# A change to a kernel

A Trainium2 kernel in raw Bass. Each change is traced through the code before it is run; then its result is given, and at the end why.

## The inputs

From the reference program:

~~~python
D_MODEL = 1024
BATCH = 1
SEQ = 512
DEPTH = 2
GRID_W = 64
CTX_LEN = 256
N_MIXERS = 3
N_MOD = 9
D_FF = 2816
EPS = 1e-6
N_FOURIER_GROUPS = 4
D_CONV = D_MODEL
CONV_K = 31
N_HEADS = 16
HEAD_DIM = D_MODEL // N_HEADS
WIN_R = 8
WIN_C = 16
Q_BLOCK_C = 16
K_BAND_C = 32
N_COL_BLOCKS = GRID_W // Q_BLOCK_C
NEG_INF = -1e30
N_LAYERS_A = len(range(0, DEPTH, N_MIXERS))
N_LAYERS_B = len(range(1, DEPTH, N_MIXERS))
N_LAYERS_C = len(range(2, DEPTH, N_MIXERS))
kernel_name = "hybrid_fnet_conformer_natten_prefix_dit"
_drawn_inputs = setup_inputs
def setup_inputs(seed: int = 0) -> dict:
    key = jax.random.key(seed)
    ks = jax.random.split(key, 24)
    D = D_MODEL
    def nrm(k, shape, s):
        return jax.random.normal(k, shape, jnp.float32) * s
    return {
        "x": nrm(ks[0], (BATCH, SEQ, D), 1.0),
        "c": nrm(ks[1], (BATCH, D), 1.0),
        "ctx": nrm(ks[2], (BATCH, CTX_LEN, D), 1.0),
        "c_ctx": nrm(ks[3], (D,), 1.0),
        "w_mod": nrm(ks[4], (DEPTH, D, N_MOD * D), 0.5 * D ** -0.5),
        "b_mod": nrm(ks[5], (DEPTH, N_MOD * D), 0.02),
        "w_ff_in": nrm(ks[6], (DEPTH, 2, D, 2 * D_FF), D ** -0.5),
        "w_ff_out": nrm(ks[7], (DEPTH, 2, D_FF, D), D_FF ** -0.5),
        "fnet_w_out": nrm(ks[8], (N_LAYERS_A, D, D), D ** -0.5),
        "fnet_b_out": nrm(ks[9], (N_LAYERS_A, D), 0.02),
        "conv_w_in": nrm(ks[10], (N_LAYERS_B, D, 2 * D_CONV), D ** -0.5),
        "conv_b_in": nrm(ks[11], (N_LAYERS_B, 2 * D_CONV), 0.02),
        "conv_w_dw": nrm(ks[12], (N_LAYERS_B, CONV_K, D_CONV), CONV_K ** -0.5),
        "conv_b_dw": nrm(ks[13], (N_LAYERS_B, D_CONV), 0.02),
        "conv_ln_g": 1.0 + nrm(ks[14], (N_LAYERS_B, D_CONV), 0.02),
        "conv_ln_b": nrm(ks[15], (N_LAYERS_B, D_CONV), 0.02),
        "conv_w_out": nrm(ks[16], (N_LAYERS_B, D_CONV, D), D_CONV ** -0.5),
        "conv_b_out": nrm(ks[17], (N_LAYERS_B, D), 0.02),
        "na_w_qkv": nrm(ks[18], (N_LAYERS_C, D, 3 * D), D ** -0.5),
        "na_q_gain": 1.0 + nrm(ks[19], (N_LAYERS_C, HEAD_DIM), 0.02),
        "na_k_gain": 1.0 + nrm(ks[20], (N_LAYERS_C, HEAD_DIM), 0.02),
        "na_rpb": nrm(ks[21], (N_LAYERS_C, N_HEADS, 2 * WIN_R - 1, 2 * WIN_C - 1), 0.1),
        "na_w_o": nrm(ks[22], (N_LAYERS_C, D, D), D ** -0.5),
    }
def setup_inputs(seed=0):
    import zlib
    import numpy as np
    out = dict(_drawn_inputs(seed))
    spreads = {}
    factors = {'fnet_b_out': 8.0,
     'conv_b_in': 8.0,
     'conv_b_dw': 8.0,
     'conv_ln_g': 8.0,
     'conv_ln_b': 8.0,
     'conv_b_out': 8.0}
    for name, (base, spread) in spreads.items():
        noise = np.random.default_rng([zlib.crc32(name.encode()), seed]).standard_normal(out[name].shape)
        drawn = base * np.exp(spread * noise) if base else spread * noise
        out[name] = __import__('jax').numpy.asarray(drawn.astype(out[name].dtype))
    for name, factor in factors.items():
        out[name] = (out[name] * factor).astype(out[name].dtype)
    return out
~~~

## The kernel

This version passes the check below. Parts that the changes do not touch are left out, as marked.

~~~python
from contextlib import ExitStack
import numpy as np
import concourse.bass as bass
from concourse import mybir
F32 = mybir.dt.float32
F32R = mybir.dt.float32r
ALU = mybir.AluOpType
ACT = mybir.ActivationFunctionType
P = 128
EPS = 1e-6
N_GROUPS = 4
def hybrid_backbone(nc, x, c, w_mod, b_mod, w_ff_in, w_ff_out, fnet_w_out, fnet_b_out, conv_w_in,
                    conv_b_in, conv_w_dw, conv_b_dw, conv_ln_g, conv_ln_b, conv_w_out, conv_b_out,
                    dft_pair, dft_tail, out):
    T = x.shape[1]
    D = x.shape[2]
    KD = D // P
    TC = T // P
    FF = w_ff_out.shape[2]
    NI = FF // (2 * P)
    TAPS = conv_w_dw.shape[1]
# ... lines 22 to 27 left out
    assert T == 512 and D == 1024 and FF == NI * 2 * P and NI % 2 == 1 and GW == 2 * P
    HEAD = 4
    ROWS = 2 * NMU
    HEAD_ROW = ROWS - HEAD
    FNET_UNITS = (NMU - HEAD - 2 - (NI - 1)) + HEAD
# ... lines 33 to 41 left out
    def before(ch, taps, less=0):
        return sum(len(t) - less for t in taps[:ch])
    TERMS = 4
    FFA, FNET, FFB, FFC, CONV, FFD = range(6)
    FF_PHASE = [FFA, FFB, FFC, FFD]
# ... lines 47 to 50 left out
    UP, DOWN, DOWN_LAST, FIRST = {}, {}, {}, {}
# ... lines 52 to 54 left out
    for ph, f in ((FFA, 0), (FNET, None), (FFB, 1), (FFC, 2), (CONV, None), (FFD, 3)):
        nxt = ph + 1
        if f is not None:
            place(x_, NI - 1), place(y_, NI - 1)
            UP[f] = FIRST[ph]
            DOWN[f] = place(z_, NI - 1)
            DOWN_LAST[f] = place(x_)
            x_, y_, z_ = y_, z_, x_
            if ph != FFD:
# ... lines 64 to 70 left out
            EXTRA_TAPS_BUF = z_
            CONV_UNITS = FIRST[ph] + [place((x_, y_, z_)[ch % 3]) for ch in range(2, KD)]
            WO_UNITS[ph] = [place(z_), place(x_), place(y_), place(z_)]
            FIRST[nxt] = [place(x_), place(y_)]
    PAIR = {FFA: 0, FNET: NI, FFB: NI + 3, FFC: 2 * NI + 3, CONV: 3 * NI + 3, FFD: 3 * NI + 9}
    TAIL = {FFA: 0, FNET: NI, FFB: NI + 1, FFC: 2 * NI + 1, FFD: 3 * NI + 1}
    HB = {"x": 0, FFA: KD}
    for prev, nxt, updates in ((FFA, FNET, NI), (FNET, FFB, 1), (FFB, FFC, NI), (FFC, CONV, NI), (CONV, FFD, 1)):
        HB[nxt] = HB[prev] + KD * updates
    NORM_H = [HB["x"], HB[FNET] - KD, HB[FNET], HB[FFC] - KD, HB[CONV] - KD, None, HB[CONV]]
    MOD_CALLS = [(0, 2, 0), (2, 4, HEAD), (4, NI + 3, HEAD + 2), (NI + 3, NMU + 2, NI + 5),
                 (NMU + 2, 2 * NMU - 4, NMU + HEAD), (2 * NMU - 4, 2 * NMU - 2, 2 * NMU - 2)]
    MOD_T_BANK = [0, 6, 0, 0, 0, 0]
    GATE_MOD = [3, 5, 6, 7]
# ... lines 85 to 90 stand in the diff
            return ctx.enter_context(nc.sbuf_tensor(name, shape, dt))
        def sem(name):
            return ctx.enter_context(nc.semaphore(name))
        h = sb("h", [P, KD, T])
        a_hi = sb("a_hi", [P, KD, T], F32R)
        a_lo = sb("a_lo", [P, KD, T], F32R)
        p_hi = sb("p_hi", [P, 2, 2, T], F32R)
        p_lo = sb("p_lo", [P, 2, 2, T], F32R)
        w_hi = [sb(f"w_hi{b}", [P, 16, P], F32R) for b in range(3)]
        w_lo = [sb(f"w_lo{b}", [P, 16, P], F32R) for b in range(3)]
        raw_pair = [sb(f"raw_pair{s}", [P, 16, 2, P]) for s in range(2)]
        raw_down = sb("raw_down", [P, 16, P])
        raw_mod = sb("raw_mod", [P, 2, 4, MU])
        mod_acc = sb("mod_acc", [P, MU])
        mod_acc_hi = sb("mod_acc_hi", [P, MU], F32R)
        mod_acc_lo = sb("mod_acc_lo", [P, MU], F32R)
        tmp_a = sb("tmp_a", [P, 2, T])
        tmp_b = sb("tmp_b", [P, 2, T])
        tmp_c = sb("tmp_c", [P, 2, T])
        sq_sum = sb("sq_sum", [P, T])
        u_pad = sb("u_pad", [P, 3, T + 2 * HALO])
        odd_tap_hi = sb("odd_tap_hi", [P, NE, P], F32R)
        odd_tap_lo = sb("odd_tap_lo", [P, NE, P], F32R)
        ident = sb("ident", [P, P])
# ... lines 115 to 124 left out
        half_gate = sb("half_gate", [P, 4, KD])
        mix_bias = sb("mix_bias", [P, 2, KD])
        tok_std = sb("tok_std", [P, TC])
        tok_rstd = sb("tok_rstd", [P, TC])
# ... lines 129 to 134 left out
        y_hi = p_hi[:].rearrange("p a b n -> p (a b) n")
        y_lo = p_lo[:].rearrange("p a b n -> p (a b) n")
        u_hi = p_hi[:].rearrange("p a b n -> p a (b n)")[:, :, 0:T + 2 * HALO]
        u_lo = p_lo[:].rearrange("p a b n -> p a (b n)")[:, :, 0:T + 2 * HALO]
        even_tap = [p[:].rearrange("p a b n -> p a (b n)")[:, :, 2 * T - NE // 2 * P:].rearrange(
            "p a (j n) -> p a j n", n=P) for p in (p_hi, p_lo)]
# ... lines 141 to 143 left out
        diag = tmp_b[:, 0].rearrange("p (t n) -> p t n", t=TC)
        x_rows = raw_mod[:].rearrange("p a b n -> p (a b n)").rearrange("p (t d) -> p t d", t=TC)
        out_rows = [raw_pair[s][:].rearrange("p a b n -> p (a b n)").rearrange("p (t d) -> p t d", t=TC)
# ... lines 147 to 151 left out
        ps = [ctx.enter_context(nc.psum_tensor(f"bank{b}", [P, 512], F32)) for b in range(8)]
        TOK_BANK, RSTD_BANK, MEAN_BANK, MOD_BANK = 4, 5, 6, 7
        HEAD_BANK = {2: 2, 3: 3}
        SEQ_BANKS = [(4, 6)] * (N_GROUPS - 1) + [(1, 2)]
# ... lines 156 to 162 left out
        s_out = sem("out_stored")
# ... lines 164 to 169 left out
        s_take = sem("chunk_for_h_ready")
        s_h = sem("h_chunk_updated")
        s_w_hi = [sem(f"w_hi_ready{b}") for b in range(3)]
        s_w = [sem(f"w_ready{b}") for b in range(3)]
# ... lines 174 to 187 left out
        s_p = sem("p_ready")
# ... lines 189 to 221 left out
        s_out_row = sem("out_rows_ready")
# ... lines 223 to 227 left out
        def tap_matrix(ch, j):
            extra = [len(t) - NE for t in PE_TAPS]
            if j < extra[ch]:
                n = sum(extra[:ch]) + j
                return w_hi[EXTRA_TAPS_BUF][:, n], w_lo[EXTRA_TAPS_BUF][:, n]
# ... lines 233 to 239 left out
        def _(sp):
            def load_pair(pair, cols0, cols1):
                dst = raw_pair[pair % 2][:].rearrange("p (s k) j n -> p s k (j n)", s=2)
                sp.dma_start(dst[:, 0], cols0).then_inc(s_pair_in[pair % 2], 16)
                sp.dma_start(dst[:, 1], cols1).then_inc(s_pair_in[pair % 2], 16)
            def ff_pair(f, i, pair):
                w = up_weights(f)
                load_pair(pair, w[:, :, bass.ds(i * 2 * P, 2 * P)], w[:, :, bass.ds(i * 2 * P + FF, 2 * P)])
# ... lines 248 to 253 left out
            def fourier_pair(pair):
                sp.dma_start(raw_pair[pair % 2][:].rearrange("p a j n -> p (a j n)"),
                             dft_pair).then_inc(s_pair_in[pair % 2], 32)
            def ff_down(f, i):
                sp.dma_start(raw_down[:].rearrange("p (j d) n -> p j (d n)", j=2),
                             down_weights(f)[:, bass.ds(i * 2, 2), :]).then_inc(s_down_in, 16)
            def mod_unit(layer, col):
                v = w_mod[layer].rearrange("(k p) n -> p k n", p=P)
                return [v[:, 4 * half:4 * half + 4, bass.ds(col, MU)] for half in range(2)]
            def mod_loads(unit, layer, col):
                for half, src in enumerate(mod_unit(layer, col)):
                    sp.wait_ge(s_mod_mac, unit * 8 - 24 + 4 * (half + 1))
                    sp.dma_start(raw_mod[:, half], src).then_inc(s_mod_in[half], 16)
            for t in range(TC):
                sp.dma_start(x_rows[:, t], x[0, t * P:(t + 1) * P, :]).then_inc(s_x_in, 16)
            def head_load(unit):
                for half, src in enumerate(mod_unit(0, unit * MU)):
                    sp.dma_start(head_rows[unit][:, 4 * half:4 * half + 4], src).then_inc(
                        s_head_in[2 * unit + half], 16)
            head_load(0)
            head_load(2)
            sp.wait_ge(s_h, KD)
            head_load(3)
            sp.wait_ge(s_mod_mac, KD)
            head_load(1)
            sp.wait_ge(s_head_sum, 1)
            ff_pair(0, 0, 0)
            sp.wait_ge(s_head_sum, 2)
            for half, src in enumerate(mod_unit(0, HEAD * MU)):
                sp.dma_start(raw_mod[:, half], src).then_inc(s_mod_in[half], 16)
            sp.wait_ge(s_mod_mac, 2 * KD)
            ff_pair(0, 1, 1)
            def converted(unit):
                sp.wait_ge(s_w[unit[0]], unit[1] + 1)
            def ff_step(f, i, unit, layer, col, load_up):
                if load_up is not None:
                    sp.wait_ge(s_w[UP[f][1][0]], i + (UP[f][1][1] + 1))
                    load_up()
                if not isinstance(i, int) or i > 0:
                    sp.wait_ge(s_w[DOWN[f][0]], i + DOWN[f][1])
                elif f == 3:
                    sp.wait_ge(s_pool_tap, before(KD, POOL_TAPS, 1))
                elif f > 0:
                    converted((None, TABLE_TAIL, DOWN_LAST[1])[f])
                ff_down(f, i)
                if unit is not None:
                    mod_loads(unit, layer, col)
            def feed_forward(f, next_pairs):
                first = PAIR[FF_PHASE[f]]
                u0 = FF_UNIT0[f]
                if u0 is not None:
# ... lines 305 to 311 left out
                with sp.Fori(0, (NI - 3) // 2) as r:
# ... lines 313 to 319 left out
                for n, i in enumerate((NI - 2, NI - 1)):
# ... lines 321 to 328 left out
            converted(DOWN_LAST[0])
            sp.dma_start(raw_down[:].rearrange("p a n -> p (a n)"), dft_tail).then_inc(s_down_in, 16)
# ... lines 331 to 333 left out
            base = HEAD + 2 + NI - 1
# ... lines 335 to 347 left out
            feed_forward(1, [lambda: ff_pair(2, 0, PAIR[FFC]), lambda: ff_pair(2, 1, PAIR[FFC] + 1)])
            feed_forward(2, [lambda: conv_pair(0, PAIR[CONV]), lambda: conv_pair(1, PAIR[CONV] + 1)])
            def conv_converted(ch):
                converted(CONV_UNITS[ch])
            for j in (2, 3):
                conv_converted(2 * j - 4)
                conv_converted(2 * j - 3)
                conv_pair(j, PAIR[CONV] + j)
            for q in range(2):
                conv_converted(2 * q + 4)
                conv_converted(2 * q + 5)
                wo_pair(conv_w_out, q, PAIR[CONV] + 4 + q)
            for q in range(2):
                converted(WO_UNITS[CONV][2 * q])
# ... lines 362 to 372 stand in the diff
            pool.memset(ident[:], 0.0).then_inc(s_const, 1)
            pool.memset(ones[:], 1.0).then_inc(s_const, 1)
            pool.memset(mean_w[:], 1.0 / D).then_inc(s_const, 1)
            pool.memset(eps_col[:], EPS).then_inc(s_const, 1)
            pool.memset(u_pad[:], 0.0).then_inc(s_const, 1)
            pool.memset(ones_r[:].bitcast(F32), 1.0).then_inc(s_const, 1)
            pool.memset(mod_rows[:], 0.0).then_inc(s_const, 1)
            pool.wait_ge(s_const, 7)
            pool.affine_select(out=ident[:], in_=ident[:], compare_op=ALU.not_equal, fill=1.0, base=0,
                               pattern=[[-1, P]], channel_multiplier=1).then_inc(s_const, 1)
            adds = 0
            for ch in range(KD):
                acc = pool_acc[:, ch % 2]
                for j in range(len(POOL_TAPS[ch]) - 1):
                    term = before(ch, POOL_TAPS) + j + 1
                    pool.wait_ge(s_term, term + 1)
                    if j == 0:
                        if ch >= 2:
                            pool.wait_ge(s_tap, before(ch - 2, DVE_TAPS) + 2)
                        pool.tensor_tensor(acc, pool_term[:, (term - 1) % TERMS], pool_term[:, term % TERMS],
                                           ALU.add).then_inc(s_pool_tap, 1)
                    else:
                        pool.wait_ge(s_pool_tap, adds)
                        pool.tensor_tensor(acc, acc, pool_term[:, term % TERMS], ALU.add).then_inc(s_pool_tap, 1)
                    adds += 1
        @block.scalar
        def _(act):
            def pair_hi(unit, pair, j):
                b = unit[0]
                act.wait_ge(s_pair_in[pair % 2], 32 * (pair // 2 + 1))
                act.activation(w_hi[b][:], raw_pair[pair % 2][:, :, j, :], ACT.Copy).then_inc(s_w_hi[b], 1)
            def down_hi(b, loads):
                act.wait_ge(s_down_in, loads)
                act.activation(w_hi[b][:], raw_down[:], ACT.Copy).then_inc(s_w_hi[b], 1)
            def mod_hi(unit, sum_before=False):
# ... lines 408 to 410 left out
                act.activation(mod_acc_hi[:], mod_acc[:], ACT.Copy).then_inc(s_mod_hi, 1)
            def squares(n, src, order, after=()):
                act.activation(table_dummy[:], eps_col[:], ACT.Sqrt)
                for o, d in enumerate(order):
                    if n == 5:
                        act.wait_ge(s_center, o + 1)
                    else:
                        act.wait_ge(s_h, NORM_H[n] + o + 1)
# ... lines 419 to 425 left out
                act.activation(tok_std[:], ps[TOK_BANK][:, 0:TC], ACT.Sqrt, bias=eps_col[:],
# ... lines 427 to 443 left out
            def gated(f, i, ch, par):
                act.wait_ge(s_gu, i * 2 + (2 * NI * f + ch + 1))
                act.activation(tmp_a[:, ch], ps[2 * ch][:], ACT.Silu).then_inc(s_silu, 1)
                act.wait_ge(s_prod, i * 2 + (2 * NI * f + ch + 1))
                act.activation(p_hi[:, par, ch], tmp_b[:, ch], ACT.Copy).then_inc(s_p_hi, 1)
            def next_hi(f, i, ch, par):
# ... lines 450 to 452 left out
                act.activation(w_hi[b][:], raw_pair[pair % 2][:, :, ch, :], ACT.Copy).then_inc(s_w_hi[b], 1)
            def ff_step(f, i, par, unit, last_step, next_unit):
                if not isinstance(i, int) or i > 0:
                    act.wait_ge(s_take, i * KD + (HB[FF_PHASE[f]] - KD))
                    down_hi(DOWN[f][0], i * 16 + 16 * TAIL[FF_PHASE[f]])
                sum_first = isinstance(i, int) and i == 1
                if unit is not None and sum_first:
                    mod_hi(unit, sum_before=True)
                gated(f, i, 0, par)
                if last_step:
                    down_hi(DOWN_LAST[f][0], 16 * (TAIL[FF_PHASE[f]] + NI))
                else:
                    next_hi(f, i, 0, par)
                if unit is not None and not sum_first:
# ... lines 467 to 470 left out
                elif next_unit is not None:
                    pair_hi(next_unit[0], next_unit[1], 0)
            def feed_forward(f, next_unit):
                u0 = FF_UNIT0[f]
                act.activation(table_dummy[:], eps_col[:], ACT.Silu)
                if u0 is not None:
# ... lines 477 to 481 left out
                if u0 is not None:
                    mod_hi(u0 - 1, sum_before=True)
                def step(i, par):
                    ff_step(f, i, par, i + (u0 - 1) if f < 2 else None, isinstance(i, int) and i == NI - 1,
                            next_unit)
                step(1, 1)
                with act.Fori(0, (NI - 3) // 2) as r:
                    for odd in range(2):
                        step(r * 2 + (2 + odd), odd)
                step(NI - 1, 0)
# ... lines 492 to 507 left out
            def spectrum_hi(g):
                for t in range(TC):
                    act.wait_ge(s_spec, TC * g + t + 1)
                    if g > 0:
                        act.wait_ge(s_seq, TC * (g - 1) + t + 1)
                    act.activation(y_hi[:, t], ps[t][:], ACT.Copy).then_inc(s_y_hi, 1)
# ... lines 514 to 517 left out
            base = HEAD + 2 + NI - 1
            for g in range(N_GROUPS):
                if g + 1 < N_GROUPS:
                    spectrum_hi(g + 1)
                for cc in range(2):
                    act.wait_ge(s_seq, TC * (g + 1))
                    act.activation(a_hi[:, 2 * g + cc], ps[SEQ_BANKS[g][cc]][:], ACT.Copy).then_inc(s_f_hi, 1)
# ... lines 525 to 531 left out
            act.wait_ge(s_take, HB[FNET] + 2)
            pair_hi(WO_UNITS[FNET][3], PAIR[FNET] + 2, 1)
            mod_hi(base + N_GROUPS - 3, sum_before=True)
            act.wait_ge(s_take, HB[FNET] + 4)
# ... lines 536 to 543 left out
            def tap_matrices(ch, j):
# ... lines 545 to 548 left out
                act.activation(tap_hi, ident[:], ACT.Identity, scale=wdw[:, ch, tap:tap + 1])
                act.activation(tap_lo, ident[:], ACT.Identity,
# ... lines 551 to 559 left out
            for ch in range(KD):
# ... lines 561 to 563 left out
                act.activation(u_hi[:, ch % 2], u_pad[:, ch % 3], ACT.Copy).then_inc(s_u_hi, 1)
# ... lines 565 to 570 left out
                for j, tap in enumerate(POOL_TAPS[ch]):
# ... lines 572 to 576 left out
                    act.activation(pool_term[:, term % TERMS], u_pad[:, ch % 3, tap:tap + T], ACT.Identity,
# ... lines 578 to 580 left out
                        for m in range((j - begin) * per, min((j - begin + 1) * per, matrices)):
                            tap_matrices(ch + 1, m)
                    if j == products - 1 - (SIGMOID_EARLY if ch == KD - 2 else 0) and ch + 1 < KD:
                        sigmoid(ch + 1)
            units = WO_UNITS[CONV]
            for j in (1, 2, 0):
                if j == 0:
                    act.wait_ge(s_pe_tap, KD)
                pair_hi(units[j], PAIR[CONV] + 4 + j // 2, j % 2)
            squares(5, y_conv, IN_ORDER)
            modulated(5, ACT.Silu, vecs[:, LN_G:LN_G + KD], vecs[:, LN_B:LN_B + KD])
            act.wait_ge(s_take, HB[CONV] + 2)
            pair_hi(units[3], PAIR[CONV] + 5, 1)
            act.wait_ge(s_take, HB[CONV] + 4)
# ... lines 595 to 606 stand in the diff
                b, use = unit
                dve.wait_ge(s_w_hi[b], use + 1)
                dve.tensor_tensor(w_lo[b][:], raw_pair[pair % 2][:, :, j, :], w_hi[b][:].bitcast(F32),
                                  ALU.subtract).then_inc(s_w[b], 1)
            def down_lo(unit):
                b, use = unit
                dve.wait_ge(s_w_hi[b], use + 1)
                dve.tensor_tensor(w_lo[b][:], raw_down[:], w_hi[b][:].bitcast(F32),
                                  ALU.subtract).then_inc(s_w[b], 1)
            def mod_mac(unit, half_ready, rows):
                for k in range(KD):
                    if k % 4 == 0:
                        half_ready(k // 4)
                    if k == 0:
                        if isinstance(unit, int) and unit > 0:
                            dve.wait_ge(s_mod_split, unit)
                        dve.tensor_scalar(mod_acc[:], rows(k), silu_c[:, 0:1], None,
                                          ALU.mult).then_inc(s_mod_mac, 1)
                    else:
                        dve.wait_ge(s_mod_mac, unit * 8 + k)
                        dve.scalar_tensor_tensor(out=mod_acc[:], in0=rows(k), scalar=silu_c[:, k:k + 1],
                                                 in1=mod_acc[:], op0=ALU.mult,
                                                 op1=ALU.add).then_inc(s_mod_mac, 1)
# ... lines 630 to 633 left out
            def mod_half_ready(loads):
                def ready(half):
                    dve.wait_ge(s_mod_in[half], loads)
# ... lines 637 to 639 left out
            def mod_row(unit):
# ... lines 641 to 643 left out
                dve.scalar_tensor_tensor(out=mod_rows[:], in0=ps[MOD_BANK][0:ROWS, :],
                                         scalar=ident[0:ROWS, bass.ds(unit, 1)], in1=mod_rows[:],
                                         op0=ALU.mult, op1=ALU.add).then_inc(s_mod_row, 1)
# ... lines 647 to 651 left out
            def row_range_columns(call, row0, row1, unit0):
# ... lines 653 to 656 left out
                dve.tensor_tensor(cols[0], src, cols[1], ALU.add).then_inc(s_mod, 1)
# ... lines 658 to 660 left out
            def square_add(n, o):
                if o == 0:
                    return
                dve.wait_ge(s_sq, KD * n + o + 1)
                if o == 1:
                    dve.tensor_tensor(sq_sum[:], tmp_a[:, 0], tmp_a[:, 1], ALU.add).then_inc(s_sq_sum, 1)
                else:
                    dve.wait_ge(s_sq_sum, ADDS * n + o - 1)
                    dve.tensor_tensor(sq_sum[:], sq_sum[:], tmp_a[:, o % 2], ALU.add).then_inc(s_sq_sum, 1)
            def token_rstd(n):
# ... lines 671 to 673 left out
                for t in range(TC):
                    dve.tensor_scalar(diag[:, t], ident[:], tok_rstd[:, t:t + 1], None,
                                      ALU.mult).then_inc(s_diag, 1)
            def normed(n, src, after=()):
# ... lines 678 to 685 left out
                for k in range(KD):
                    if k >= 2:
                        dve.wait_ge(s_a_full, KD * n + k - 1)
                    dve.tensor_tensor(tmp_b[:, k % 2], src[:, k], ps[RSTD_BANK][:], ALU.mult).then_inc(s_t, 1)
                    if k >= 1:
                        lo(k - 1)
                lo(KD - 1)
            def gated(f, i, ch, par):
                dve.wait_ge(s_silu, i * 2 + (2 * NI * f + ch + 1))
                dve.tensor_tensor(tmp_b[:, ch], tmp_a[:, ch], ps[2 * ch + 1][:], ALU.mult).then_inc(s_prod, 1)
                dve.wait_ge(s_p_hi, i * 2 + (2 * NI * f + ch + 1))
                dve.tensor_tensor(p_lo[:, par, ch], tmp_b[:, ch], p_hi[:, par, ch].bitcast(F32),
                                  ALU.subtract).then_inc(s_p, 1)
            def flush(f, done, d):
# ... lines 700 to 705 stand in the diff
            def ff_step(f, i, par, unit, last_step, next_unit, after_down):
                down_lo((DOWN[f][0], i + (DOWN[f][1] - 1)))
                if after_down is not None:
                    after_down()
                if unit is not None:
                    mod_mac(unit, mod_half_ready(i * 16 + 16 * (FF_UNIT0[f] - HEAD + 2)), ring_rows)
                if unit is not None and after_down is not None:
                    mod_lo(unit)
                gated(f, i, 0, par)
                if last_step:
                    down_lo(DOWN_LAST[f])
                else:
                    next_lo(f, i, 0, par)
                if unit is not None and after_down is None:
                    mod_lo(unit)
                gated(f, i, 1, par)
                if unit is not None:
# ... lines 723 to 727 left out
                elif next_unit is not None:
                    pair_lo(next_unit[0], next_unit[1], 0)
            def feed_forward(f, n, next_unit):
                u0 = FF_UNIT0[f]
                if u0 is not None:
# ... lines 733 to 735 left out
                if u0 is not None:
# ... lines 737 to 739 left out
                if u0 is not None:
                    mod_row(u0 - 2)
                    mod_lo(u0 - 1)
                def gate_columns():
                    if u0 is not None:
                        mod_row(u0 - 1)
                    if f == 0:
                        mod_columns(1)
                    la, v = f // 2, 2 if f % 2 == 0 else 8
                    dve.wait_ge(s_mod, GATE_MOD[f])
                    dve.tensor_scalar(half_gate[:, f], mod[:, la, v * KD:(v + 1) * KD], 0.5, None,
                                      ALU.mult).then_inc(s_gate, 1)
                    dve.wait_ge(s_gate, f + 1)
                def step(i, par, last_step, after_down=None):
                    ff_step(f, i, par, i + (u0 - 1) if f < 2 else None, last_step, next_unit, after_down)
                step(1, 1, False, gate_columns)
                with dve.Fori(0, (NI - 3) // 2) as r:
# ... lines 757 to 768 stand in the diff
                    dve.scalar_tensor_tensor(out=h[:, d], in0=ps[o % 4][:],
                                             scalar=mod[:, layer, 5 * KD + d:5 * KD + d + 1], in1=h[:, d],
                                             op0=ALU.mult, op1=ALU.add).then_inc(s_h, 1)
                    if o >= 1:
                        square_add(n, o - 1)
                    for at, work in after:
                        if at == o:
                            work()
                    if unit is not None and o in (1, 3, 5):
                        m = unit - 4 + o // 2
                        mod_row(m)
                        mod_lo(m + 1)
                        if o < 5:
                            mod_mac(m + 2, mod_half_ready(16 * (m + 5 - HEAD)), ring_rows)
                if unit is not None:
                    mod_row(unit - 1)
                square_add(n, KD - 1)
            def add_mixer_bias(layer, col):
                dve.wait_ge(s_mod, (4, 6)[layer])
                dve.tensor_tensor(mix_bias[:, layer], mod[:, layer, 5 * KD:6 * KD], vecs[:, col:col + KD],
                                  ALU.mult).then_inc(s_bias, 1)
                dve.wait_ge(s_bias, (KD + 1) * layer + 1)
                for d in range(KD):
                    dve.tensor_scalar(h[:, d], h[:, d], mix_bias[:, layer, d:d + 1], None,
                                      ALU.add).then_inc(s_bias, 1)
                dve.wait_ge(s_bias, (KD + 1) * (layer + 1))
            for d in range(KD):
                dve.wait_ge(s_take, d + 1)
                dve.tensor_copy(h[:, d], ps[d % 4][:]).then_inc(s_h, 1)
                if d >= 1:
                    square_add(0, d - 1)
            square_add(0, KD - 1)
            def head_mac(unit):
                def ready(half):
                    dve.wait_ge(s_head_in[2 * unit + half], 16)
                mod_mac(unit, ready, lambda k: head_rows[unit][:, k])
            def head_row(unit):
# ... lines 806 to 810 left out
                dve.scalar_tensor_tensor(out=mod_rows[:], in0=ps[HEAD_BANK[unit]][0:ROWS, :],
                                         scalar=ident[0:ROWS, HEAD_ROW + unit:HEAD_ROW + unit + 1],
                                         in1=mod_rows[:], op0=ALU.mult, op1=ALU.add).then_inc(s_head_row, 1)
# ... lines 814 to 830 left out
            for v in range(NV):
                dve.tensor_scalar(bmv[:, :, v], bm[:, :, v], 1.0 if v % 3 == 1 else 0.0, None,
                                  ALU.add).then_inc(s_vec, 1)
# ... lines 834 to 840 left out
            def spectrum_lo(g):
                for t in range(TC):
                    dve.wait_ge(s_y_hi, TC * g + t + 1)
# ... lines 844 to 852 left out
            unit = HEAD + 2 + NI - 1
# ... lines 854 to 889 left out
            for ch in range(KD + 1):
                if ch < KD:
# ... lines 892 to 894 left out
                    dve.scalar_tensor_tensor(out=u_pad[:, ch % 3, HALO:HALO + T], in0=ps[2 * (ch % 2)][:],
                                             scalar=vecs[:, B_IN + ch:B_IN + ch + 1], in1=tmp_a[:, ch % 2],
                                             op0=ALU.add, op1=ALU.mult).then_inc(s_u, 1)
# ... lines 898 to 910 left out
                for j, tap in enumerate(DVE_TAPS[c1]):
                    src, w = u_pad[:, c1 % 3, tap:tap + T], wdw[:, c1, tap:tap + 1]
                    if j == 0 and apart:
                        dve.tensor_scalar(even, src, w, None, ALU.mult).then_inc(s_tap, 1)
# ... lines 915 to 925 left out
                    dve.scalar_tensor_tensor(out=dst, in0=src, scalar=w, in1=acc, op0=ALU.mult,
                                             op1=ALU.add).then_inc(s_tap, 1)
                dve.wait_ge(s_tap, taps + n_taps)
                if apart:
                    dve.tensor_tensor(y_conv[:, c1], y_conv[:, c1], even, ALU.add).then_inc(s_merge, 1)
                    dve.wait_ge(s_merge, c1 + 1)
                    dve.wait_ge(s_pe_tap, c1 + 1)
                dve.tensor_tensor(y_conv[:, c1], y_conv[:, c1], bank, ALU.add).then_inc(s_merge, 1)
                if c1 >= 1:
# ... lines 935 to 937 left out
                    dve.tensor_tensor(sq_sum[:], y_conv[:, 0] if c1 == 1 else sq_sum[:], y_conv[:, c1],
                                      ALU.add).then_inc(s_y_sum, 1)
            units = WO_UNITS[CONV]
            pair_lo(units[0], PAIR[CONV] + 4, 0)
            dve.wait_ge(s_mean, 1)
            for d in range(KD):
                dve.tensor_tensor(y_conv[:, d], y_conv[:, d], ps[MEAN_BANK][:],
                                  ALU.subtract).then_inc(s_center, 1)
                if d >= 1:
                    square_add(5, d - 1)
            square_add(5, KD - 1)
            token_rstd(5)
            normed(5, y_conv, [(3, lambda: pair_lo(units[1], PAIR[CONV] + 4, 1)),
                               (5, lambda: pair_lo(units[2], PAIR[CONV] + 5, 0))])
            project(6, 1, [(2, lambda: pair_lo(units[3], PAIR[CONV] + 5, 1)),
                           (5, lambda: pair_lo(FIRST[FFD][0], PAIR[FFD], 0))])
            pair_lo(FIRST[FFD][1], PAIR[FFD], 1)
# ... lines 955 to 967 stand in the diff
                pe.matmul(bank, wh, xh, start=start, stop=False, skip_group_check=True)
                pe.matmul(bank, wl, xh, start=False, stop=False, skip_group_check=True)
                return pe.matmul(bank, wh, xl, start=False, stop=stop, skip_group_check=True)
            def mod_sum(unit):
                pe.wait_ge(s_mod_split, unit + 1)
                pe.matmul(ps[MOD_BANK][0:ROWS, :], ones_r[:], mod_acc_hi[:], start=True, stop=False,
                          skip_group_check=True)
                pe.matmul(ps[MOD_BANK][0:ROWS, :], ones_r[:], mod_acc_lo[:], start=False, stop=True,
                          skip_group_check=True).then_inc(s_mod_sum, 1)
            def mod_transpose(call):
                pe.wait_ge(s_mod_row, MOD_CALLS[call][1])
                bank = ps[MOD_T_BANK[call]]
                for j in range(UC):
                    ins = pe.transpose(bank[:, j * ROWS:(j + 1) * ROWS], mod_rows[:, j * P:(j + 1) * P],
                                       ident[0:ROWS, 0:ROWS])
                ins.then_inc(s_mod_t, 1)
            def head_sum(unit):
                for half in range(2):
                    pe.wait_ge(s_head_in[2 * unit + half], 16)
                    for k in range(4 * half, 4 * half + 4):
                        ins = pe.matmul(ps[HEAD_BANK[unit]][0:ROWS, :], silu_c[:, k:k + 1].to_broadcast([P, ROWS]),
                                        head_rows[unit][:, k], start=k == 0, stop=k == KD - 1)
                ins.then_inc(s_head_sum, 1)
            def token_sums(n):
                pe.wait_ge(s_sq_sum, ADDS * (n + 1))
                for t in range(TC):
                    ins = pe.matmul(ps[TOK_BANK][:, t:t + 1], sq_sum[:, t * P:(t + 1) * P], ones[:, 0:1],
                                    start=True, stop=True, skip_group_check=True)
                ins.then_inc(s_tok, 1)
            def spread_rstd(n):
                for t in range(TC):
                    pe.wait_ge(s_diag, TC * n + t + 1)
                    ins = pe.matmul(ps[RSTD_BANK][:, t * P:(t + 1) * P], ones[:], diag[:, t], start=True,
                                    stop=True, skip_group_check=True)
                ins.then_inc(s_rb, 1)
            def in_chunk(b, banks, n, waits_a, done):
                for k in range(KD):
                    if waits_a:
                        pe.wait_ge(s_a_hi, KD * n + k + 1)
                    for s in range(2):
                        tile_hi, tile_lo = w_hi[b][:, s * KD + k], w_lo[b][:, s * KD + k]
# ... lines 1009 to 1014 left out
                    for s in range(2):
                        ins = pe.matmul(ps[banks + s][:], w_hi[b][:, s * KD + k], a_lo[:, k], start=False,
                                        stop=k == KD - 1, skip_group_check=True)
                ins.then_inc(done, 1)
            def up(f, i, ch, n, waits_a):
                b, use = UP[f][ch]
                pe.wait_ge(s_w[b], i + (use + 1))
                if not (isinstance(i, int) and i == 0):
                    pe.wait_ge(s_prod, i * 2 + (2 * NI * f + ch - 1))
                in_chunk(b, 2 * ch, n, waits_a, s_gu)
            def down(f, done, par, unit, last=False):
                b = DOWN_LAST[f][0] if last else DOWN[f][0]
                pe.wait_ge(s_w[b], DOWN_LAST[f][1] + 1 if last else done + (DOWN[f][1] + 1))
                pe.wait_ge(s_p, done * 2 + (2 * NI * f + 2))
                for d in range(KD):
                    if d >= 4:
                        pe.wait_ge(s_h, done * KD + (HB[FF_PHASE[f]] + d - 3))
                    else:
                        pe.wait_ge(s_h, done * KD + (HB[FF_PHASE[f]] + d - 3))
                    if d == 3 and unit is not None:
                        pe.wait_ge(s_mod_row, unit + 1)
                    for j in range(2):
                        ins = product(ps[4 + d % 4][:], w_hi[b][:, j * KD + d], w_lo[b][:, j * KD + d],
                                      p_hi[:, par, j], p_lo[:, par, j], j == 0, j == 1)
                    ins.then_inc(s_take, 1)
            def feed_forward(f, n):
# ... lines 1041 to 1043 left out
                if u0 is not None:
                    pe.wait_ge(s_mod_row, u0 - 2)
                    mod_sum(u0 - 2)
                def step(i, par, late_unit=False):
# ... lines 1048 to 1051 left out
                        if f == 0:
                            mod_transpose(1)
                    up(f, i, 1, n, False)
                    unit = None
                    if late_unit:
                        pe.wait_ge(s_mod_row, u0)
                    if f < 2:
                        unit = i + (u0 - 1)
                        if not late_unit:
                            pe.wait_ge(s_h, i * KD + (HB[FF_PHASE[f]] - KD))
                        mod_sum(unit)
                    down(f, i - 1, 1 - par, unit)
                step(1, 1, late_unit=u0 is not None)
                with pe.Fori(0, (NI - 3) // 2) as r:
# ... lines 1066 to 1071 stand in the diff
            def project(layer, uses, order_waits, n, unit=None):
                o = 0
                for j, (b, use) in enumerate(uses):
                    pe.wait_ge(s_w[b], use + 1)
                    for dd in range(2):
                        if o >= 4:
                            pe.wait_ge(s_h, NORM_H[n] + o - 3)
                        for k in range(KD):
                            if o == 0:
                                pe.wait_ge(*order_waits(k))
                            ins = product(ps[o % 4][:], w_hi[b][:, dd * KD + k], w_lo[b][:, dd * KD + k],
                                          a_hi[:, k], a_lo[:, k], k == 0, k == KD - 1)
                        ins.then_inc(s_take, 1)
                        o += 1
                    if unit is not None:
# ... lines 1087 to 1090 left out
            pe.transpose(ps[MOD_BANK][:, C_COL:C_COL + KD], vec_rows[C_COL:C_COL + KD],
                         ident[0:KD, 0:KD]).then_inc(s_c_t, 1)
            pe.wait_ge(s_x_in, 16 * TC)
            for d in range(KD):
                if d >= 4:
                    pe.wait_ge(s_h, d - 3)
                for t in range(TC):
                    ins = pe.transpose(ps[d % 4][:, t * P:(t + 1) * P], x_rows[:, t, d * P:(d + 1) * P], ident[:])
                ins.then_inc(s_take, 1)
            pe.wait_ge(s_silu_c, 1)
            pe.wait_ge(s_h, KD)
# ... lines 1102 to 1105 left out
            pe.transpose(ps[6][:, 0:64], vec_rows, ident[0:64, 0:64])
            V = NV * KD
            for la in range(2):
                pe.transpose(ps[6][:, 64 + la * V:64 + (la + 1) * V], bmod_rows[:, la], ident[0:V, 0:V])
            for k in range(KD):
                ins = pe.transpose(ps[6][:, 256 + 32 * k:256 + 32 * k + TAPS], wdw_rows[:, k],
                                   ident[0:TAPS, 0:TAPS])
            ins.then_inc(s_vec_t, 1)
# ... lines 1114 to 1122 left out
            base = HEAD + 2 + NI - 1
            unit = base
            b_chan, b_seq = FIRST[FNET][0][0], (FIRST[FNET][1][0], TABLE_TAIL[0])
            pe.wait_ge(s_w[b_chan], FIRST[FNET][0][1] + 1)
            th = [w[b_chan][:].rearrange("p (z k a) n -> p z k (a n)", z=2, k=2)[:, 0] for w in (w_hi, w_lo)]
            def channel_dft(g):
                for t in range(TC):
                    if g > 0:
                        pe.wait_ge(s_y, TC * (g - 1) + t + 1)
                    for k in range(2):
# ... lines 1133 to 1135 left out
                        tok = slice(t * P, (t + 1) * P)
                        ins = product(ps[t][:], a_hi[:, kk, tok], a_lo[:, kk, tok], th[0][:, k], th[1][:, k],
                                      k == 0, k == 1)
                    ins.then_inc(s_spec, 1)
            def sequence_dft(g):
                if g == N_GROUPS - 1:
                    pe.wait_ge(s_y, TC * g + SEQ_BANKS[g][1] + 1)
                elif g > 0:
                    pe.wait_ge(s_f, 2 * g)
                for t in range(TC):
                    if g == 0 and t % 2 == 0:
                        b, use = (FIRST[FNET][1], TABLE_TAIL)[t // 2]
                        pe.wait_ge(s_w[b], use + 1)
                    pe.wait_ge(s_y, TC * g + t + 1)
                    tabs = [w[b_seq[t // 2]][:].rearrange("p (t s a) n -> p t s (a n)", t=2, s=2)[:, t % 2]
                            for w in (w_hi, w_lo)]
                    for cc in range(2):
                        for s in range(2):
                            ch = slice(s * GW + cc * P, s * GW + (cc + 1) * P)
                            ins = product(ps[SEQ_BANKS[g][cc]][:], y_hi[:, t, ch], y_lo[:, t, ch], tabs[0][:, s],
                                          tabs[1][:, s], t == 0 and s == 0, t == TC - 1 and s == 1)
                    ins.then_inc(s_seq, 1)
# ... lines 1158 to 1167 left out
            pe.wait_ge(s_h, HB[FNET] + 5)
# ... lines 1169 to 1177 left out
            def conv_taps(ch):
# ... lines 1179 to 1182 left out
                for j, tap in enumerate(PE_TAPS[ch]):
                    pe.wait_ge(s_diag_tap, before(ch, PE_TAPS) + j + 1)
                    tap_hi, tap_lo = tap_matrix(ch, j)
                    ins = product(ps[4 + ch % 2][:], tap_hi, tap_lo,
                                  u_hi[:, ch % 2, tap:tap + T], u_lo[:, ch % 2, tap:tap + T],
                                  j == 0, j == n - 1)
                ins.then_inc(s_pe_tap, 1)
            for ch in range(KD):
                b, use = CONV_UNITS[ch]
                pe.wait_ge(s_w[b], use + 1)
                if ch >= 2:
                    pe.wait_ge(s_u, ch - 1)
                in_chunk(b, 2 * (ch % 2), 4, ch == 0, s_cgu)
                if ch >= 1:
                    conv_taps(ch - 1)
            conv_taps(KD - 1)
            pe.wait_ge(s_y_sum, KD - 1)
            pe.matmul(ps[MEAN_BANK][:], mean_w[:], sq_sum[:], start=True, stop=True).then_inc(s_mean, 1)
            token_sums(5)
            spread_rstd(5)
            project(1, WO_UNITS[CONV], lambda k: (s_a, KD * 5 + k + 1), 6)
# ... lines 1204 to 1216 stand in the diff
    ang = 2 * np.pi * ((kc[:, None] * kc[None, :]) % gw) / gw
    chan = np.concatenate([np.cos(ang), np.sin(ang)], axis=1) / np.sqrt(gw)
    ks = np.arange(T)
    ang = 2 * np.pi * ((ks[:, None] * ks[None, :]) % T) / T
    seq = np.concatenate([np.cos(ang), -np.sin(ang)], axis=1) / np.sqrt(T)
    unit0 = np.zeros((P, 16, P))
    unit0[:, :8] = chan.reshape(2, P, 4, P).transpose(1, 0, 2, 3).reshape(P, 8, P)
    rows = seq.reshape(T // P, P, 2 * T).transpose(1, 0, 2)
    unit1 = rows[:, :2].reshape(P, 16, P)
    pair = np.stack([unit0, unit1], axis=2).reshape(P, -1)
    tail = rows[:, 2:].reshape(P, -1)
    return pair.astype(np.float32), tail.astype(np.float32)
_INS = ["x", "c", "w_mod", "b_mod", "w_ff_in", "w_ff_out", "fnet_w_out", "fnet_b_out", "conv_w_in", "conv_b_in",
        "conv_w_dw", "conv_b_dw", "conv_ln_g", "conv_ln_b", "conv_w_out", "conv_b_out"]
# ... lines 1231 to 1248 left out
~~~

## The check

Each version is built for the chip and then run in the instruction-level simulator with its race detector on. The run must end, and the outputs must be finite and agree with the reference within bounds. A version can fail by a data race, a semaphore race, a deadlock, NaN or inf, wrong values, a read of memory that it has not written, or a refusal by the build. The simulator fills memory that was never written with NaN and refuses most reads of bytes that still belong to an earlier tile.

## Change 1, to the kernel above

~~~diff
--- before.py
+++ after.py
@@ -85,6 +85,11 @@
     ADDS = KD - 1
     WO_ORDER = [4 * q + j + 2 * dd for q in range(2) for j in range(2) for dd in range(2)]
     IN_ORDER = list(range(KD))
+    HT = T // 2
+    HALF = [slice(0, HT), slice(HT, T)]
+    LAST = HB[FFD] + KD * (NI - 1)
+    OUT_ORDER = [(2 * hf + t, half) for hf in range(2) for half in range(2) for t in range(2)]
+    OUT_BY_ACT = [0, 1, 2, 3, 5, 7]
     ctx = ExitStack()
     with ctx:
         def sb(name, shape, dt=F32):
@@ -362,11 +367,10 @@
                 converted(WO_UNITS[CONV][2 * q + 1])
                 ff_pair(3, q, PAIR[FFD] + q)
             feed_forward(3, None)
-            for half in range(2):
-                for t in range(TC):
-                    sp.wait_ge(s_out_row, half * TC + t + 1)
-                    sp.dma_start(out[0, t * P:(t + 1) * P, half * 512:(half + 1) * 512],
-                                 out_rows[0][:, t, half * 512:(half + 1) * 512]).then_inc(s_out, 16)
+            for n, (t, half) in enumerate(OUT_ORDER):
+                sp.wait_ge(s_out_row, n + 1)
+                sp.dma_start(out[0, t * P:(t + 1) * P, half * 512:(half + 1) * 512],
+                             out_rows[0][:, t, half * 512:(half + 1) * 512]).then_inc(s_out, 16)
             sp.wait_ge(s_out, 16 * 2 * TC)
         @block.gpsimd
         def _(pool):
@@ -595,12 +599,13 @@
             pair_hi(FIRST[FFD][0], PAIR[FFD], 0)
             rms(6, WO_ORDER, 1, 6, [(5, lambda: pair_hi(FIRST[FFD][1], PAIR[FFD], 1))])
             feed_forward(3, None)
-            for n in range(2 * TC):
-                if n % 2:
+            for n, (t, half) in enumerate(OUT_ORDER):
+                if n in OUT_BY_ACT:
                     act.wait_ge(s_out_t, n + 1)
-                    act.wait_ge(s_out_row, n)
-                    act.activation(out_rows[0][:, n % TC, (n // TC) * 512:(n // TC + 1) * 512],
-                                   ps[n][:], ACT.Copy).then_inc(s_out_row, 1)
+                    if n:
+                        act.wait_ge(s_out_row, n)
+                    act.activation(out_rows[0][:, t, half * 512:(half + 1) * 512],
+                                   ps[n % 4][:], ACT.Copy).then_inc(s_out_row, 1)
         @block.vector
         def _(dve):
             def pair_lo(unit, pair, j):
@@ -700,6 +705,11 @@
                 dve.wait_ge(s_take, done * KD + (HB[FF_PHASE[f]] + d + 1))
                 dve.scalar_tensor_tensor(out=h[:, d], in0=ps[4 + d % 4][:], scalar=half_gate[:, f, d:d + 1],
                                          in1=h[:, d], op0=ALU.mult, op1=ALU.add).then_inc(s_h, 1)
+            def flush_half(f, hf, d):
+                hs = HALF[hf]
+                dve.wait_ge(s_take, LAST + KD * hf + d + 1)
+                dve.scalar_tensor_tensor(out=h[:, d, hs], in0=ps[4 + d % 4][:, hs], scalar=half_gate[:, f, d:d + 1],
+                                         in1=h[:, d, hs], op0=ALU.mult, op1=ALU.add).then_inc(s_h, 1)
             def next_lo(f, i, ch, par):
                 b, use = UP[f][ch]
                 pair_lo((b, i + (use + 1)), PAIR[FF_PHASE[f]] + par + 1, ch)
@@ -757,12 +767,16 @@
                     for odd in range(2):
                         step(r * 2 + (2 + odd), odd, False)
                 step(NI - 1, 0, True)
+                if n is None:
+                    for hf in range(2):
+                        for d in range(KD):
+                            flush_half(f, hf, d)
+                    return
                 for d in range(KD):
                     flush(f, NI - 1, d)
-                    if d >= 1 and n is not None:
+                    if d >= 1:
                         square_add(n, d - 1)
-                if n is not None:
-                    square_add(n, KD - 1)
+                square_add(n, KD - 1)
             def project(n, layer, after, unit=None):
                 for o, d in enumerate(WO_ORDER):
                     dve.wait_ge(s_take, NORM_H[n] + o + 1)
@@ -955,13 +969,12 @@
             token_rstd(6)
             normed(6, h)
             feed_forward(3, None, None)
-            for n in range(2 * TC):
-                if n % 2 == 0:
+            for n, (t, half) in enumerate(OUT_ORDER):
+                if n not in OUT_BY_ACT:
                     dve.wait_ge(s_out_t, n + 1)
-                    if n:
-                        dve.wait_ge(s_out_row, n)
-                    dve.tensor_copy(out_rows[0][:, n % TC, (n // TC) * 512:(n // TC + 1) * 512],
-                                    ps[n][:]).then_inc(s_out_row, 1)
+                    dve.wait_ge(s_out_row, n)
+                    dve.tensor_copy(out_rows[0][:, t, half * 512:(half + 1) * 512],
+                                    ps[n % 4][:]).then_inc(s_out_row, 1)
         @block.tensor
         def _(pe):
             def product(bank, wh, wl, xh, xl, start, stop):
@@ -1066,6 +1079,8 @@
                     for odd in range(2):
                         step(r * 2 + (2 + odd), odd)
                 step(NI - 1, 0)
+                if f == 3:
+                    return
                 down(f, NI - 1, 0, None, last=True)
                 if f < 3:
                     mod_transpose(2 if f == 0 else 3 + f)
@@ -1204,13 +1219,31 @@
             token_sums(6)
             spread_rstd(6)
             feed_forward(3, 6)
-            for n in range(2 * TC):
-                if n == 0:
-                    pe.wait_ge(s_h, HB[FFD] + KD * NI)
+            def last_down(hf, ds):
+                hs, b = HALF[hf], DOWN_LAST[3][0]
+                for d in ds:
+                    pe.wait_ge(s_h, LAST + KD * (hf if d >= 4 else 0) + d - 3)
+                    for j in range(2):
+                        ins = product(ps[4 + d % 4][:, hs], w_hi[b][:, j * KD + d], w_lo[b][:, j * KD + d],
+                                      p_hi[:, 0, j, hs], p_lo[:, 0, j, hs], j == 0, j == 1)
+                    ins.then_inc(s_take, 1)
+            def out_transpose(n):
+                t, half = OUT_ORDER[n]
+                pe.wait_ge(s_h, LAST + KD * (n // 4) + 4 * half + 4)
+                if n >= 4:
+                    pe.wait_ge(s_out_row, n - 3)
                 for j in range(4):
-                    d = (n // TC) * 4 + j
-                    ins = pe.transpose(ps[n][:, j * P:(j + 1) * P], h[:, d, (n % TC) * P:(n % TC + 1) * P], ident[:])
+                    ins = pe.transpose(ps[n % 4][:, j * P:(j + 1) * P], h[:, 4 * half + j, t * P:(t + 1) * P], ident[:])
                 ins.then_inc(s_out_t, 1)
+            pe.wait_ge(s_w[DOWN_LAST[3][0]], DOWN_LAST[3][1] + 1)
+            pe.wait_ge(s_p, 2 * NI * 4)
+            last_down(0, range(KD))
+            last_down(1, range(4))
+            for n in range(4):
+                out_transpose(n)
+            last_down(1, range(4, KD))
+            for n in range(4, 8):
+                out_transpose(n)
 def dft_tables(T, D):
     gw = D // N_GROUPS
     kc = np.arange(gw)
~~~

### Trace

1. The hunks in order.
 - Constants: HT, HALF, LAST, OUT_ORDER, OUT_BY_ACT.
 - SP: the output DMAs follow OUT_ORDER and wait on `s_out_row`.
 - ACT: copies n in OUT_BY_ACT from `ps[n % 4]` into `out_rows[0]`.
 - DVE: new `flush_half`; the last flush of f=3 is done in column halves; copies n=4 and 6.
 - PE: `feed_forward(3)` returns before its last `down`; new `last_down` (banks 4 to 7, `s_take`) and `out_transpose` (banks 0 to 3, `s_out_t`).

2. Constants. NI = 2816/256 = 11 and KD = 8. HB runs FFA 8, FNET 96, FFB 104, FFC 192, CONV 280, FFD 288, so LAST = 288 + 80 = 368. OUT_ORDER is (0,0),(1,0),(0,1),(1,1),(2,0),(3,0),(2,1),(3,1) as (t, half): eight distinct blocks covering the output.

3. SP. Each DMA waits `s_out_row` at n+1, eight DMAs add 128, and the end waits `16 * 2 * TC` = 128. Are the increments ordered? ACT n=0 has no predecessor; every later copy on ACT or DVE has `wait_ge(s_out_row, n)`. The value n+1 therefore means exactly copies 0..n. The chain closes the question.

4. ACT and DVE copies. ACT does 0,1,2,3,5,7 and DVE does 4 and 6. Each waits `s_out_t` at n+1, and one PE transpose group increments it per n. `out_rows[0]` is `raw_pair[0]`: who last read it? FFD pair 42+10 = 52 lies in slot 0; it is read for the up weights, which PE waits for through `s_w` in `up(3, 10, ch)`. The output transposes come later, so the overwrite is ordered.

5. Does `last_down` have its inputs? The early return follows `step(NI - 1, 0)`, whose call `down(f, i - 1, 1 - par, unit)` did index 9, so `s_take` stands at 368. The down index left is 10, with parity 0, and `p_hi[:, 0, j, hs]` matches. `s_p` is waited at 2*11*4 = 88, all gated products, and `s_w` at DOWN_LAST+1, the converted last weights. Both precede the first matmul.

6. `flush_half` counts. hf=0, d=0 waits `s_take` 369; d=7 waits 376; hf=1, d=0 waits 377; d=7 waits 384. PE increments 8, then 4, then 4, in that order. DVE increments `s_h` from 368 to 384. RAW on h: at hf=0, d=0, PE issued only after `s_h` 365, which includes the previous flush of chunk 0. The counts agree.

7. `last_down(0, d)`: `LAST + KD * (hf if d >= 4 else 0) + d - 3`. For d=0 this is 365: the previous step's flush of d=4, also bank 4, is finished. For d=3 it is 368, bank 7. For d=4 it is 369: `flush_half(f, 0, 0)` has left bank 4. For d=7 it is 372: `flush_half(f, 0, 3)` has left bank 7. All four banks are safe in the first half.

8. `last_down(1, d)` for d<4: the bracket yields 0, so d=0 waits 365, d=1 366, d=2 367, d=3 368. PE has already waited 372, so these add nothing. The last user of bank 4 is `flush_half(f, 0, 4)`, which reads `ps[4][:, 0:256]` and brings `s_h` to 373. Is 373 waited anywhere before PE writes `ps[4][:, 256:512]`? The only waits between are those at 365 and 372. Nothing orders the two.

9. Do the bytes overlap? DVE reads columns 0 to 255 and PE writes 256 to 511, so the bytes are disjoint, and the wait at 365 does cover the previous full-width reader of the right half. At byte level the order suffices. `start=True` clears written bits over the whole 2 KiB bank, but the left group is already stopped and its data are kept, so the values survive too.

10. Does disjointness suffice in PSUM? The Trainium skill's PSUM page states that two engines touching one bank and quadrant at the same time collide, a TensorE write against a VectorE read included, even at disjoint columns; its rule is to guard by bank, not by address. Both accesses span all 128 partitions of bank 4. The same holds for d=1, 2, 3: banks 5, 6, 7 against `flush_half(f, 0, 5..7)`, which need 374, 375, 376 while PE asks for 366 to 368.

11. Could timing hide it? For bank 4, PE still does d=5, 6, 7 in between, 18 matmuls, so the DVE read may well be over. Bank 7 is reused after d=0, 1, 2 of the second half, a similar gap. The overlap is not certain in time, but it is unordered: DVE may lag, and no semaphore makes PE stand back. A detector that judges order by semaphores meets it at d=0 of the second half.

12. `last_down(1, d)` for d>=4: 368+8+d-3, so d=4 waits 377, `flush_half(f, 1, 0)`, and d=7 waits 380. This also covers every first-half flush. These four are ordered, which sets the first four apart.

13. `out_transpose`. n=0 waits 372: chunks 0 to 3, left half, and t=0 lies in columns 0 to 127. n=2 waits 376, n=4 waits 380, n=6 waits 384. Banks 0 to 3 were last read by the Silu activations (banks 0 and 2) and the gated products (banks 1 and 3), covered by `s_p` at 88. n=4 waits `s_out_row` 1, so bank 0 has been copied; n=7 waits 4, so bank 3 has been copied. No hazard found here.

14. Deadlock? PE transposes 0 to 3 need only first-half flushes, whose `s_take` values are already given. ACT copies 0 to 3 without DVE. DVE reaches copy 4 after `flush_half(f, 1, 7)`, fed by `last_down(1, range(4, KD))`, which waits 377 to 380 from the takes already posted. No cycle.

15. Weighing. Counts, values, output order and liveness hold. The one open place is step 8: PE writes the right half of banks 4 to 7 while DVE's read of the left half is not ordered before it. It is disjoint in bytes, which leaves some chance that a byte-level check lets it through; at bank level it is an unordered pair on every schedule. The forecast is a PSUM bank conflict reported as a data race.

Verdict before the run: it fails with a data race (chance of passing: 33 in 100).

### Result

The version failed with a data race.

~~~text
PsumBankConflict: PSUM bank conflict (core 0): DVE READ(bank4) and the earlier PE WRITE(bank4) both use PSUM bank 4, partitions 0-31, and nothing orders them: the earlier instruction is PE instruction #7785 and engine DVE is only synchronized with PE instructions through #7766.
Prior Instruction I-9926 :  PE Matmult wait:S[h_chunk_updated]>=365 out=[dt.float32@bank4_set+256:[[512, 128], [1, 256]]] in=[dt.float32r@p_hi_set+256:[[2048, 128], [1, 256]], dt.float32r@w_hi1_set:[[2048, 128], [1, 128]]] start_tensor_calc=True stop_tensor_calc=False tile_size=(128, 128) tile_position=(0, 0) 
Current Instruction I-4651 : DVE TensorScalarPtr wait:S[chunk_for_h_ready]>=373 out=[dt.float32@h_set+2048:[[4096, 128], [1, 256]]] in=[dt.float32@bank4_set:[[512, 128], [1, 256]], dt.float32@half_gate_set+28:[[32, 128], [1, 1]], dt.float32@h_set+2048:[[4096, 128], [1, 256]]] op0=AluOpType.mult reverse0=False op1=AluOpType.add reverse1=False apply_transpose=False is_tensor_scalar_addr=False is_scalar_tensor_tensor=True is_tensor_tensor_scan=False negate_second_output=False  update:S[h_chunk_updated]++1
~~~

## Trying a fix

Steps 8 and 10 found it: PE #7785 waits 365 and writes `bank4_set+256` in `last_down(1, 0)`; DVE's `flush_half(3, 0, 4)`, take 373, reads bank 4, ordered only through #7766. A repair needs waits 373 to 376 for d = 0 to 3.

~~~diff
--- before.py
+++ after.py
@@ -1223,5 +1223,5 @@
                 hs, b = HALF[hf], DOWN_LAST[3][0]
                 for d in ds:
-                    pe.wait_ge(s_h, LAST + KD * (hf if d >= 4 else 0) + d - 3)
+                    pe.wait_ge(s_h, LAST + KD * hf + d - 3)
                     for j in range(2):
                         ins = product(ps[4 + d % 4][:, hs], w_hi[b][:, j * KD + d], w_lo[b][:, j * KD + d],
~~~

The second half now waits 373 to 380, each count given by the DVE read that last used the same bank; the first half keeps 365 to 372. Flushes 373 to 376 need only takes already posted by `last_down(0, range(KD))`, so no cycle arises. Transposes 0 to 3 then start after 376, above their own 372 and 376. Totals stay 384. The remaining risk is a second conflict hidden behind the first, though banks 0 to 3 appear ordered. Chance of passing: 91 in 100.

The patched version passed the check.

The run confirms that waits of 373 to 376 cure the fault, with no second conflict or deadlock behind it; the patched version was not run on a chip. Each of the first four right-half groups now waits for the left-half flush that reads its own bank, and it may still overlap the later flushes, which read other banks; the pass stays split into halves. In the forecast, "above their own 372 and 376" is false for transposes 2 and 3: their wait is exactly 376.

## Why change 1 failed

The Trainium skill's PSUM page sets the rule per bank and quadrant: a TensorE write that overlaps a VectorE read there raises `PSUM_COLLISION`, disjoint columns included, and the reader mostly gets wrong data. A chip run would be harmed whenever the two overlap. Before the change, `down` wrote each bank at full width once per use, and its `d - 3` wait covered that bank's previous flush.

The trace in hindsight. The forecast was right, and by the right cause: steps 8 and 10 decided it, finding the missing 373 and applying the bank rule to disjoint columns. Step 8 has one false count: "The only waits between are those at 365 and 372". Between the two writes of bank 4, PE also waits 370 and 371; the highest is still 372, so the finding stands.

The result settles step 11's doubt whether "the DVE read may well be over": in the failing run the checker met the PE write before the DVE read. It also settles step 15's doubt about a byte-level check: the checker judges by bank.

To carry over. When a pass over a PSUM bank is split into column halves, recount the writer's wait for every reuse of that bank, including the first chunks of the second half. Disjoint columns do not replace a wait for the other engine's read of the same bank and quadrant.
